# A change to a kernel

A Trainium2 kernel in raw Bass. Each change is traced through the code before it is run; then its result is given, and at the end why.

## The inputs

From the reference program:

~~~python
D_MODEL = 1024
BATCH = 1
SEQ = 512
DEPTH = 1
RET_HEADS = 4
RET_DK = 64
RET_DV = 128
RET_CHUNK = 128
DSA_HEADS = 8
DSA_KV_HEADS = 2
DSA_HD = 64
IDX_HEADS = 8
IDX_HD = 64
TOPK_MAX = 256
Q_BLOCK = 128
N_EXPERTS = 32
TOP_K = 4
D_EXPERT = D_MODEL
SWIGLU_LIMIT = 7.0
SWIGLU_ALPHA = 1.702
MOE_BLOCK = 128
EPS = 1e-6
RET_W = RET_HEADS * RET_DV
DSA_W = DSA_HEADS * DSA_HD
MIX_W = RET_W + DSA_W
IN_SPLITS = (RET_HEADS * RET_DK,
             RET_HEADS * RET_DK,
             RET_W,
             RET_W,
             DSA_HEADS * DSA_HD,
             DSA_KV_HEADS * DSA_HD,
             DSA_KV_HEADS * DSA_HD,
             IDX_HEADS * IDX_HD,
             IDX_HD,
             IDX_HEADS)
IN_COLS = sum(IN_SPLITS)
kernel_name = 'hybrid_retention_dsa_moe_layer'
_drawn_inputs = setup_inputs
def setup_inputs(seed: int = 0) -> dict:
    key = jax.random.key(seed)
    ks = jax.random.split(key, 16)
    f32 = jnp.float32
    def nrm(k, shape, scale):
        return jax.random.normal(k, shape, f32) * scale
    return {
        'x': nrm(ks[0], (BATCH, SEQ, D_MODEL), 1.0),
        'c': nrm(ks[1], (BATCH, D_MODEL), 1.0),
        'ada_w': nrm(ks[2], (DEPTH, D_MODEL, 6 * D_MODEL), 0.5 * D_MODEL ** -0.5),
        'ada_b': nrm(ks[3], (DEPTH, 6 * D_MODEL), 0.02),
        'norm1_g': 1.0 + nrm(ks[4], (DEPTH, D_MODEL), 0.02),
        'w_in': nrm(ks[5], (DEPTH, D_MODEL, IN_COLS), D_MODEL ** -0.5),
        'mix_scale': 1.0 + nrm(ks[6], (DEPTH, MIX_W), 0.02),
        'w_o': nrm(ks[7], (DEPTH, MIX_W, D_MODEL), MIX_W ** -0.5),
        'norm2_g': 1.0 + nrm(ks[8], (DEPTH, D_MODEL), 0.02),
        'router_w': nrm(ks[9], (DEPTH, D_MODEL, N_EXPERTS), D_MODEL ** -0.5),
        'router_b': nrm(ks[10], (DEPTH, N_EXPERTS), 0.01),
        'w_gu': nrm(ks[11], (DEPTH, N_EXPERTS, D_MODEL, 2 * D_EXPERT), D_MODEL ** -0.5),
        'b_gu': nrm(ks[12], (DEPTH, N_EXPERTS, 2 * D_EXPERT), 0.01),
        'w_down': nrm(ks[13], (DEPTH, N_EXPERTS, D_EXPERT, D_MODEL), D_EXPERT ** -0.5),
        'b_down': nrm(ks[14], (DEPTH, N_EXPERTS, D_MODEL), 0.01),
        'final_g': 1.0 + nrm(ks[15], (D_MODEL,), 0.02),
    }
def setup_inputs(seed=0):
    import zlib
    import numpy as np
    out = dict(_drawn_inputs(seed))
    spreads = {}
    factors = {'norm1_g': 3.105,
     'mix_scale': 6.937,
     'norm2_g': 11.527,
     'router_b': 21.462,
     'b_gu': 43.538,
     'b_down': 180.167,
     'final_g': 22.802}
    for name, (base, spread) in spreads.items():
        noise = np.random.default_rng([zlib.crc32(name.encode()), seed]).standard_normal(out[name].shape)
        drawn = base * np.exp(spread * noise) if base else spread * noise
        out[name] = __import__('jax').numpy.asarray(drawn.astype(out[name].dtype))
    for name, factor in factors.items():
        out[name] = (out[name] * factor).astype(out[name].dtype)
    return out
~~~

## The kernel

This version passes the check below. Parts that the changes do not touch are left out, as marked.

~~~python
import math
from contextlib import ExitStack
import numpy as np
import concourse.bass as bass
from concourse import mybir
ALU = mybir.AluOpType
ACT = mybir.ActivationFunctionType
AX = mybir.AxisListType
F32 = mybir.dt.float32
F32R = mybir.dt.float32r
BF16 = mybir.dt.bfloat16
I32 = mybir.dt.int32
U32 = mybir.dt.uint32
P = 128
D = 1024
S = 512
T = S // P
# ... lines 18 to 23 left out
E = 32
K = 4
# ... lines 26 to 28 left out
CAP = P
BLOCKS = S // CAP
OVER = (S * K) // (CAP + 1)
ITEMS = E + OVER
# ... lines 33 to 37 left out
SLOT = 2048
SLOTS = 6
# ... lines 40 to 42 left out
GU, DN = 8, 4
CHUNKS = GU + DN
PARTS = 4
HALF = SLOT // 2
AHEAD = 4
# ... lines 48 to 70 left out
KEY_COLS = HD + IH
def parts_through(h):
# ... lines 73 to 79 stand in the diff
H_DVE = 5
def build(nc, x, c, ada_w, ada_b, norm1_g, w_in, mix_scale, w_o, norm2_g, router_w, router_b,
# ... lines 82 to 85 left out
    w_gu, b_gu, w_down, b_down = w_gu[0], b_gu[0], w_down[0], b_down[0]
    xn2_dram = nc.dram_tensor("xn2_rows", (S, D), F32, kind="Internal").ap()
# ... lines 88 to 93 stand in the diff
        def sb(name, shape, dt=F32):
            return ctx.enter_context(nc.sbuf_tensor(name, shape, dt))
        def sem(name):
            return ctx.enter_context(nc.semaphore(name))
        banks = ctx.enter_context(nc.psum_tensor("bank", [P, 4096], F32))
        bank = [banks[:, 512 * i:512 * i + 512] for i in range(8)]
        ring = sb("ring", [P, SLOTS * SLOT])
        xs = sb("xs", [P, T, D])
# ... lines 102 to 104 left out
        def view(at, *dims):
            n = int(np.prod(dims))
            assert at + n <= AREA, (at, dims)
            v = area[:, at:at + n]
            if len(dims) == 2:
                v = v.rearrange("p (a b) -> p a b", a=dims[0])
            if len(dims) == 3:
                v = v.rearrange("p (a b c) -> p a b c", a=dims[0], b=dims[1])
            return v
# ... lines 114 to 142 left out
        xn2 = view(0, T, D)
        rw = view(4096, KD, E)
        lgt = view(4352, T, E)
        isq = view(11264, 2 * K, P)
        isl = view(12288, 2 * K, P)
# ... lines 148 to 150 left out
        xg = view(16384, D)
        xgT = view(4608, KD, P)
        uc = view(11264, D)
        ys = view(12288, D)
        sg = view(13312, D)
        act = view(17408, D)
        g2_row = view(9216, D)
# ... lines 158 to 164 stand in the diff
        dist = sb("dist", [P, S])
        future = sb("future", [P, S])
        iota_p = dist[:, 0:P]
        after = dist[:, P:2 * P]
        vec_in = view(0, P)[0:72, :]
        eid = sb("eid", [P, 1])
        tok4 = sb("tok4", [P, T * K])
# ... lines 172 to 193 left out
        gates = sb("gates", [P, T, K])
# ... lines 195 to 199 left out
        over_i = sb("over_i", [1, 17], I32)
# ... lines 201 to 206 left out
        e_hi = sb("e_hi", [P, PARTS, SLOT], F32R)
        tail_at = area_at + (nc.sbuf_base - area_at) % 512
        e_lo_at = [nc.sbuf_base, nc.sbuf_base + 4 * SLOT, tail_at, tail_at + 4 * SLOT]
        e_lo = [nc.alloc_sbuf_tensor_at(f"e_lo{n}", [P, SLOT], F32R, offset=at) for n, at in enumerate(e_lo_at)]
# ... lines 211 to 215 left out
        ring_more = sb("ring_more", [P, 2 * SLOT])
# ... lines 217 to 220 left out
            ro = hT[:, 0:4, :].rearrange("p t (h e) -> p t h e", h=RH)
# ... lines 222 to 234 stand in the diff
        dstf, empty = routes[:, 1536:1584], routes[:, 1584:1632]
        dst_i, tok_i = routes[:, 1632:1680].bitcast(I32), routes[:, 1680:1736].bitcast(I32)
# ... lines 237 to 241 left out
        hi_ready, lo_ready, chunk_used = sem("hi_ready"), sem("lo_ready"), sem("chunk_used")
# ... lines 243 to 279 left out
        tables_ready, bias_in, bias_stored = sem("tables_ready"), sem("bias_in"), sem("bias_stored")
# ... lines 281 to 289 stand in the diff
        all_scattered = sem("all_scattered")
        last_rows_in = sem("last_rows_in")
        y_in = [sem(f"y_in{t}") for t in range(T)]
        gates_ready, gates_stored, gate_in = sem("gates_ready"), sem("gates_stored"), sem("gate_in")
        sum_stored, aidx_ready = sem("sum_stored"), sem("aidx_ready")
        last_root, out_ready, out_done = sem("last_root"), sem("out_ready"), sem("out_done")
        def slot(n):
            s = n % SLOTS
            return ring[:, s * SLOT:(s + 1) * SLOT]
# ... lines 299 to 331 left out
            def at(self, c):
                return self.n0 + c
# ... lines 334 to 338 left out
        class Later:
            def __init__(self, i):
                self.i = i
            def at(self, c):
                return self.i * CHUNKS + (c - DN)
            def raw_slot(self, c):
                return c % SLOTS
            def landed(self, c):
                s = c % SLOTS
                return raw_in[s], self.i * 32 + 16 * (c // SLOTS + (1 if s >= 4 else 0))
        def rows_of(t):
            rows = ring[:, t * K * D:(t + 1) * K * D] if t < T - 1 else ring_more[:]
# ... lines 351 to 355 left out
        def _(sp):
            sp.dma_start(cs[:], c.rearrange("o (p k) -> p (o k)", p=P)).then_inc(small_in, 16)
            sp.dma_start(vec_in[0:48, :], ada_b.rearrange("o (j p) -> (o j) p", p=P)).then_inc(small_in, 16)
            sp.dma_start(vec_in[48:56, :], norm1_g.rearrange("o (j p) -> (o j) p", p=P)).then_inc(small_in, 16)
            sp.dma_start(vec_in[56:64, :], norm2_g.rearrange("o (j p) -> (o j) p", p=P)).then_inc(small_in, 16)
            sp.dma_start(vec_in[64:72, :], mix_scale.rearrange("o (j p) -> (o j) p", p=P)).then_inc(small_in, 16)
            for t in range(T):
                sp.dma_start(xs[:, t, :], x[t * P:(t + 1) * P, :]).then_inc(x_in[t], 16)
            def load(n, dst, src):
                sp.dma_start(dst, src).then_inc(landed[n % SLOTS], 16)
# ... lines 366 to 369 left out
            def slot_free(n):
                which = SEQUENCE[n]
                if which == "A":
                    sp.wait_ge(ada_used, LOAD_A.index(n) + 1)
                elif which == "B":
                    sp.wait_ge(rest_used, LOAD_B.index(n) + 1)
                elif which == "W":
                    sp.wait_ge(w_lo_ready, parts_through(2 * LOAD_W.index(n) + 1))
# ... lines 378 to 408 left out
            def gu_chunk(period, c, e):
                s = period.raw_slot(c)
                sp.dma_start(raw(s), w_gu[e, c * P:(c + 1) * P, :]).then_inc(raw_in[s], 16)
            def down_chunk(period, c, q, e):
                s = period.raw_slot(c)
                src = w_down[e, 2 * q * P:(2 * q + 2) * P, :].rearrange("(p k) n -> p k n", k=2)
                sp.dma_start(raw(s).rearrange("p (k n) -> p k n", k=2), src).then_inc(raw_in[s], 16)
            def raw_free(period, c):
                sp.wait_ge(lo_ready, period.at(c) - (SLOTS - 1))
            def up_bias(e):
                for g in range(4):
                    sp.dma_start(bias_g[32 * g:32 * g + 3, :], bias_g_dram[g, e, :, :]).then_inc(g_rows_in, 16)
            def opening(i, e):
                period = Opening(i)
                for c in range(GU):
                    if c == 6:
                        if i == 0:
                            sp.wait_ge(bias_stored, 16)
                        else:
                            sp.wait_ge(chunk_used, period.at(0) - (CHUNKS - 1))
# ... lines 429 to 431 left out
                    elif c == 0:
                        sp.wait_ge(rest_used, 2 * KD)
                    elif 2 <= c < 5:
                        sp.wait_ge(wo_used, c - 1)
                    elif c == 5:
                        sp.wait_ge(dve_full, D_["o31"] + 1)
# ... lines 438 to 448 left out
            def closing(i, e_before):
                period = Later(i)
                for q in range(DN):
                    raw_free(period, q)
                    down_chunk(period, q, q, e_before)
            sp.wait_ge(act_taken, A_RV + 2 * T)
            for g in range(4):
                rows = slice(32 * g, 32 * g + 32)
                sp.dma_start(b_raw[rows, 0:512], b_gu[:, 512 * g:512 * g + 512]).then_inc(bias_in, 16)
            opening(0, 0)
# ... lines 459 to 464 stand in the diff
                e_first = sp.value_load(over_i[0:1, 0:1], min_val=0, max_val=E - 1)
                opening(E, e_first)
                with sp.Fori(E + 1, ITEMS) as i:
                    e = sp.value_load(over_i[0:1, bass.ds(i - E, 1)], min_val=0, max_val=E - 1)
                    e_before = sp.value_load(over_i[0:1, bass.ds(i - (E + 1), 1)], min_val=0, max_val=E - 1)
# ... lines 470 to 475 stand in the diff
            for n in range(2 * T):
                t, cols = n // 2, half_cols(n)
                sp.wait_ge(out_ready, n + 1)
                sp.dma_start(out[t * P:(t + 1) * P, cols], xs[:, t, cols]).then_inc(out_done, 16)
            sp.wait_ge(out_done, 16 * 2 * T)
        @block.gpsimd
        def _(pool):
            steps = [0]
            def done(ins):
                steps[0] += 1
                ins.then_inc(pool_step, 1)
                pool.wait_ge(pool_step, steps[0])
            done(nc.gpsimd.memset(ones[:], 1.0))
            done(nc.gpsimd.memset(epsc[:], EPS))
            done(nc.gpsimd.memset(future[:], 0.0))
# ... lines 491 to 507 left out
            for g in range(4):
                at = (2 * D, 2 * D + 512, 5 * D, 5 * D + 512)[g]
# ... lines 510 to 519 left out
            done(nc.gpsimd.affine_select(out=after, in_=ones[:], compare_op=ALU.is_gt, fill=0.0, base=0,
                                         pattern=[[1, P]], channel_multiplier=-1))
# ... lines 522 to 527 stand in the diff
                pool.dma_start(g_dram[g // 2:g // 2 + 1, (g % 2) * 512:(g % 2) * 512 + 512],
                               g_vals[32 * g:32 * g + 1, :]).then_inc(g_stored, 16)
# ... lines 530 to 537 left out
            for g in range(4):
                pool.dma_start(b_down_cols[32 * g:32 * g + 32, :],
                               b_down[:, 256 * g:256 * g + 256]).then_inc(b_down_in, 16)
            pool.wait_ge(bias_in, 16 * 4)
            done(nc.gpsimd.tensor_scalar(b_raw[64:128, :], b_raw[64:128, :], 1.0, None, ALU.add))
# ... lines 543 to 549 left out
            pool.dma_start(g2_row, g_dram[1].partition_broadcast(P)).then_inc(last_rows_in, 16)
            pool.dma_start(fg_row, final_g.partition_broadcast(P)).then_inc(last_rows_in, 16)
            for t in range(T):
# ... lines 553 to 555 left out
                pool.dma_start(sum_dram[t * P:(t + 1) * P, :], xs[:, t, :]).then_inc(sum_stored, 16)
            pool.wait_ge(xn2_stored, 16 * T)
            last_token, last_row = pool.to_reg(S - 1), pool.to_reg(S * K - 1)
            def gather():
                pool.indirect_dma_start(out=xg, out_offset=None, in_=xn2_dram,
                                        in_offset=bass.IndirectOffsetOnAxis(ap=gidx[:, 0:1], axis=0),
                                        bounds_check=last_token, oob_is_err=False).then_inc(gathered, 16)
            done(nc.gpsimd.memset(tok_i[:, 48:56], 0))
            pool.wait_ge(b_down_in, 64)
            pool.wait_ge(last_rows_in, 32)
            for g in range(4):
                rows = slice(32 * g, 32 * g + 32)
# ... lines 568 to 573 stand in the diff
                gather()
                pool.sem_clear(gidx_ready)
            pool.wait_ge(lists_ready, 1)
            take_rows(slice(1, 2))
            def bring(i, after):
# ... lines 579 to 601 stand in the diff
                if i is 1:
                    bring(1, slice(3, 4))
                    store(1, slice(0, 1))
                    return
                after, before = pool.snap(i + 2), pool.snap(i - 1)
                bring(i, bass.ds(after, 1))
                store(i, bass.ds(before, 1))
            def closing(i):
                store(i, slice(i - 1, i))
                pool.wait_ge(scattered, i * 16)
            opening(0)
            pool.wait_ge(gates_ready, 1)
            pool.dma_start(gate_dram.rearrange("(t p k) o -> p t (k o)", t=T, k=K), gates[:]).then_inc(gates_stored, 16)
            pool.wait_ge(gates_stored, 16)
            pool.wait_ge(sum_stored, 16 * T)
# ... lines 617 to 626 stand in the diff
                    steady(i)
                closing(ITEMS)
            nc.gpsimd.memset(sidx[:], 0).then_inc(all_scattered, 1)
        @block.scalar
        def _(a):
            steps = [0]
            def done(ins):
                steps[0] += 1
                ins.then_inc(act_step, 1)
                a.wait_ge(act_step, steps[0])
            def copy(dst, src, scale=1.0):
                return nc.scalar.activation(dst, src, ACT.Copy, scale=scale)
# ... lines 639 to 646 left out
            copy(nmax[:, 0, 0:1], ident[:, 0:1]).then_inc(y_ready, 1)
            nc.scalar.activation(rt[:, 0:T], ss[:, 0:T], ACT.Sqrt, scale=1.0 / D, bias=epsc[:]).then_inc(rms_root, 1)
            a.wait_ge(rms_inv, 1)
            for t in range(T):
                copy(xn[:, t, :], xs[:, t, :], ri[:, t:t + 1]).then_inc(xn_ready, 1)
            j = A_VEC
            a.wait_ge(act_full, j + 1)
            copy(vecT[:], abank(j)[:, 0:72]).then_inc(act_taken, 1)
            def w_hi_part(h):
# ... lines 656 to 662 left out
                copy(split_half(w_hi, h), w_half(h)).then_inc(w_hi_ready, 1)
            w_hi_part(0)
            a.wait_ge(affine_ready, 1)
            for k in range(KD):
# ... lines 667 to 670 left out
                else:
                    affine(h_whole[k], hbank(k)[:], a1[:, k:k + 1], modA[:, k:k + 1]).then_inc(act_taken, 1)
                    a.wait_ge(act_taken, j + 1)
                    copy(h_hi[:, k, :], h_whole[k]).then_inc(h_hi_ready, 1)
            for h in range(2, AHEAD):
                w_hi_part(h)
            def take(j, dst, scale=1.0, src=None):
                a.wait_ge(act_full, j + 1)
                copy(dst, abank(j)[:] if src is None else src, scale).then_inc(act_taken, 1)
            a.wait_ge(act_full, A_IK + 1)
            copy(ikT[0:HD, :], abank(A_IK)[0:HD, :]).then_inc(key_copied, 1)
            copy(iwT, abank(A_IK)[HD:KEY_COLS, :]).then_inc(act_taken, 1)
# ... lines 683 to 711 left out
            def rows_out_of_bank(half):
                a.wait_ge(rest_used, KD * (half + 1))
                copy(mrow[:, half, :], bank[7][:]).then_inc(mrow_ready, 1)
# ... lines 715 to 769 left out
            def retention_out(k):
                j = A_MIX + k
                a.wait_ge(act_full, j + 1)
                copy(hT[:, k, :], abank(j)[:], vecT[:, 64 + k:65 + k]).then_inc(act_taken, 1)
# ... lines 774 to 785 left out
            def normal(t):
# ... lines 787 to 791 left out
                copy(xn2[:, t, :], xs[:, t, :], ri[:, t:t + 1]).then_inc(xn2_ready, 1)
# ... lines 793 to 802 left out
            def hi(period, c):
                a.wait_ge(*period.landed(c))
                if period.i is not first or c >= PARTS:
                    a.wait_ge(chunk_used, period.at(c) - (PARTS - 1))
                copy(e_hi[:, c % PARTS, :], raw(period.raw_slot(c))).then_inc(hi_ready, 1)
# ... lines 808 to 818 left out
            def x_parts(i):
                for half in range(2):
# ... lines 821 to 827 left out
                    copy(x_hi[:, 4 * half:4 * half + 4, :], xgT[:, 4 * half:4 * half + 4, :]).then_inc(xhi_ready, 1)
# ... lines 829 to 833 left out
            def glu(i, full):
                a.wait_ge(chunk_used, full)
                nc.scalar.activation(sg, banks[:, 0:1024], ACT.Gelu_apprx_sigmoid).then_inc(glu_ready, 1)
# ... lines 837 to 853 left out
            def last_steady():
# ... lines 855 to 862 left out
                for half in range(2):
                    a.wait_ge(at_full, 2 * E + (half - 1))
                    copy(x_hi[:, 4 * half:4 * half + 4, :],
# ... lines 866 to 868 left out
            def closing(i):
                act_parts(i)
# ... lines 871 to 874 left out
            nc.scalar.activation(gates[:], dgate[:], ACT.Exp).then_inc(gate_exp, 1)
            opening(0)
# ... lines 877 to 885 stand in the diff
                    hi(Opening(E), c)
                opening(E)
# ... lines 888 to 898 stand in the diff
        @block.tensor
        def _(pe):
# ... lines 901 to 912 left out
            pe.transpose(abank(A_VEC)[:, 0:72], vec_in, ident[0:72, 0:72]).then_inc(act_full, 1)
# ... lines 914 to 1004 left out
            def by_token(o, h, t):
                pair, rows = slice(h % AHEAD, h % AHEAD + 2), slice(t * P, (t + 1) * P)
# ... lines 1007 to 1200 left out
            def table_turned():
                pe.wait_ge(table_in, 1)
                pe.transpose(bank[5][:, 0:P], tabT, ident[:]).then_inc(table_full, 1)
# ... lines 1204 to 1232 left out
            def gate_up(period):
# ... lines 1234 to 1239 left out
                for b in range(4):
                    rows = slice(32 * b, 32 * b + 3)
                    pe.matmul(bank[b][:], ones_b[rows, :], bias_g[rows, :], start=True, stop=False)
                for c in range(GU):
                    pe.wait_ge(lo_ready, period.at(c) + 1)
# ... lines 1245 to 1250 left out
                    mm.then_inc(chunk_used, 1)
                    if i is 0:
                        beside_first(c)
            def down(period, c0, between=None):
                i = period.i
                pe.wait_ge(y_ready, i)
                pe.wait_ge(alo_ready, i * 2)
                for n in range(DN):
                    c = c0 + n
                    pe.wait_ge(lo_ready, period.at(c) + 1)
                    for k in range(2):
                        kk = 2 * n + k
                        for q in range(2):
                            cols = slice(k * D + q * 512, k * D + q * 512 + 512)
# ... lines 1265 to 1267 left out
                            mm = pe.matmul(bank[4 + q][:], act_lo[:, kk, :], hi, start=False, stop=(kk == KD - 1))
# ... lines 1269 to 1274 stand in the diff
                for c in range(DN):
                    pe.wait_ge(lo_ready, period.at(c) + 1)
                    for k in range(2):
                        kk = 2 * c + k
                        for q in range(2):
                            cols = slice(k * D + q * 512, k * D + q * 512 + 512)
                            hi, lo = e_hi[:, c % PARTS, cols], e_lo[c % PARTS][:, cols]
                            pe.matmul(bank[q][:], x_hi[:, kk, :], hi, start=(kk == 0), stop=False)
# ... lines 1283 to 1288 stand in the diff
                for half in range(2):
# ... lines 1290 to 1294 left out
            def steady(i):
                period = Later(i)
# ... lines 1297 to 1305 left out
            def last_act_turn():
# ... lines 1307 to 1309 left out
                for half in range(2):
                    for q in range(4):
                        mm = pe.transpose(bank[6 + half][:, q * P:(q + 1) * P],
                                          pairs[:, 2 * half + q // 2, q % 2, :], ident[:])
                    mm.then_inc(at_full, 1)
            def last_steady():
                period = Later(E - 1)
# ... lines 1317 to 1321 left out
            def closing(i):
                pe.wait_ge(act_ready, i)
                act_turn(i, 0)
                act_turn(i, 1)
                down(Later(i), 0)
            opening(0)
# ... lines 1328 to 1336 stand in the diff
                    pe.wait_ge(alo_ready, 2 * E + (half - 1))
                    x_turn(E, half)
                pe.wait_ge(y_ready, E + 1)
                opening(E)
# ... lines 1341 to 1369 stand in the diff
            def done(ins):
                steps[0] += 1
                ins.then_inc(dve_step, 1)
                v.wait_ge(dve_step, steps[0])
            tt, ts, stt = nc.vector.tensor_tensor, nc.vector.tensor_scalar, nc.vector.scalar_tensor_tensor
            v.wait_ge(csig_ready, 1)
            tt(sc_c[:], cs[:], csig[:], ALU.mult).then_inc(silu_ready, 1)
            v.wait_ge(rms_root, 1)
            nc.vector.reciprocal(ri[:, 0:T], rt[:, 0:T]).then_inc(rms_inv, 1)
            def w_lo_part(h):
                v.wait_ge(w_hi_ready, parts_through(h))
                tt(split_half(w_lo, h), w_half(h), split_half(w_hi, h).bitcast(F32),
# ... lines 1382 to 1389 left out
            stt(out=a1[:], in0=modA[:, 8:16], scalar=1.0, in1=vecT[:, 48:56], op0=ALU.add,
                op1=ALU.mult).then_inc(affine_ready, 1)
            v.wait_ge(affine_ready, 1)
            w_lo_part(0)
            for k in range(KD):
                if k < H_DVE:
                    v.wait_ge(act_taken, A_HT + k + 1)
                    ts(h_whole[k], hbank(k)[:], a1[:, k:k + 1], modA[:, k:k + 1], ALU.mult,
                       ALU.add).then_inc(h_copied, 1)
# ... lines 1399 to 1401 left out
                tt(h_lo[:, k, :], h_whole[k], h_hi[:, k, :].bitcast(F32), ALU.subtract).then_inc(h_lo_ready, 1)
            for h in range(2, 10):
                w_lo_part(h)
            for n in range(3 * IH):
# ... lines 1406 to 1409 left out
                stt(out=o, in0=rel[:, n % 3, 0:w], scalar=iw[:, t, h:h + 1],
                    in1=future[:, S - w:S] if h == 0 else o, op0=ALU.mult, op1=ALU.add).then_inc(rel_added, 1)
                v.wait_ge(rel_added, n + 1)
            def lo(period, c):
                v.wait_ge(hi_ready, period.at(c) + 1)
                tt(e_lo[c % PARTS][:], raw(period.raw_slot(c)), e_hi[:, c % PARTS, :].bitcast(F32),
                   ALU.subtract).then_inc(lo_ready, 1)
            def x_rest(i):
                for half in range(2):
                    v.wait_ge(xhi_ready, i * 2 + (half + 1))
                    at = slice(4 * half, 4 * half + 4)
                    tt(x_lo[:, at, :], xgT[:, at, :], x_hi[:, at, :].bitcast(F32), ALU.subtract).then_inc(xlo_ready, 1)
# ... lines 1422 to 1445 left out
            for t in range(T):
                v.wait_ge(rgsig_ready, t + 1)
                tt(rgs[:, t, :], dbank(D_RG + t)[:], rsig[:, t, :], ALU.mult).then_inc(dve_taken, 1)
            def gate_rows():
                v.wait_ge(g_bias_in, 64)
                v.wait_ge(mrow_ready, 3)
                for half in range(2):
                    at = slice(64 * half, 64 * half + 64)
                    tt(g_vals[at, :], mrow[at, half, :], g_vals[at, :], ALU.add).then_inc(g_ready, 1)
            v.wait_ge(decay_ready, RH)
            for h in range(RH):
# ... lines 1457 to 1460 left out
                for m in range(T):
                    j = D_RS + h * T + m
                    v.wait_ge(dve_full, j + 1)
                    tt(rs[:, h % 2, RS_AT[m]:RS_AT[m] + RS_W[m]], dbank(j)[:, 0:RS_W[m]],
                       decay[:, h, 0:RS_W[m]], ALU.mult).then_inc(dve_taken, 1)
# ... lines 1466 to 1516 left out
            def choose(t):
                j = D_[f"l{t}"]
                v.wait_ge(dve_full, j + 1)
                tt(lgt[:, t, :], dbank(j)[:, 0:E], rb[:], ALU.add).then_inc(dve_taken, 1)
# ... lines 1521 to 1527 left out
                nc.vector.tensor_reduce(hot32[:, t, :], o.rearrange("p k e -> p e k"), AX.X,
                                        ALU.add).then_inc(hot_ready, 1)
            def place(t):
# ... lines 1531 to 1533 left out
                tt(hotC, hot[:, c4, :], dbank(j)[:, 0:E].unsqueeze(1).broadcast_to((P, K, E)),
                   ALU.mult).then_inc(dve_taken, 1)
# ... lines 1536 to 1554 left out
            def first_places(t):
                done(nc.vector.tensor_copy(first_rank[:, t:t + 1], dbank(D_[f"c{t}"])[:, 0:1]))
                ts(first_slots[:, t, :], iota_p, first_rank[:, t:t + 1], hot32[:, t, 0:1], ALU.is_equal,
                   ALU.mult).then_inc(first_ready, 1)
# ... lines 1559 to 1589 left out
            tt(dgate[:], top8[:, :, 0:K], top8[:, :, 0:1].broadcast_to((P, T, K)), ALU.subtract).then_inc(gate_diff, 1)
# ... lines 1591 to 1610 left out
            done(nc.vector.tensor_reduce(pos[:], tab, AX.X, ALU.max))
            done(ts(flag[:], pos[:], 0.0, None, ALU.is_gt))
# ... lines 1613 to 1616 left out
            ts(sel16[:], iota_p[:, 0:16], pos[:, 0:1], flag[:, 0:1], ALU.is_equal, ALU.mult).then_inc(table_in, 1)
            lo(Opening(0), 7)
            v.wait_ge(gate_exp, 1)
# ... lines 1620 to 1633 stand in the diff
            lists(E, 48).then_inc(tables_ready, 1)
            v.wait_ge(last_rows_in, 32)
            def clip(i, full):
                v.wait_ge(chunk_used, full)
                ts(uc, banks[:, 1024:2048], LIMIT + 1.0, 1.0 - LIMIT, ALU.min, ALU.max).then_inc(up_ready, 1)
            def swiglu(i):
# ... lines 1640 to 1651 stand in the diff
                for c in range(PARTS if i else GU, GU):
                    lo(period, c)
# ... lines 1654 to 1658 left out
            def steady(i):
                period, after = Later(i), Later(i + 1)
# ... lines 1661 to 1663 left out
                for c in range(6, CHUNKS - 1):
# ... lines 1665 to 1672 left out
            def last_steady():
                i = E - 1
                period, after = Later(i), Later(i + 1)
# ... lines 1676 to 1678 left out
                for c in range(6, CHUNKS - 1):
                    lo(period, c)
                clip(i, period.at(GU))
                lo(period, CHUNKS - 1)
# ... lines 1683 to 1685 left out
                for half in range(2):
                    v.wait_ge(ahi_ready, 2 * E + (half - 1))
# ... lines 1688 to 1696 stand in the diff
                v.wait_ge(y_ready, i + 1)
            opening(0)
# ... lines 1699 to 1708 stand in the diff
                opening(E)
# ... lines 1710 to 1715 stand in the diff
                for n in (2 * t, 2 * t + 1):
# ... lines 1717 to 1733 stand in the diff
_OUTS = [((1, S, D), "float32")]
def kernel(**inputs):
# ... lines 1736 to 1739 left out
    for name in _INS:
        a = np.ascontiguousarray(inputs[name])
        arrays[f"in_{name}"] = a
        args.append(nc.dram_tensor(f"in_{name}", a.shape, mybir.dt.from_np(a.dtype), kind="ExternalInput").ap())
    for i, (shape, dtype) in enumerate(_OUTS):
        args.append(nc.dram_tensor(f"out_{i}", shape, mybir.dt.from_np(np.dtype(dtype)),
                                   kind="ExternalOutput").ap())
# ... lines 1747 to 1749 left out
~~~

## The check

Each version is built for the chip and then run in the instruction-level simulator with its race detector on. The run must end, and the outputs must be finite and agree with the reference within bounds. A version can fail by a data race, a semaphore race, a deadlock, NaN or inf, wrong values, a read of memory that it has not written, or a refusal by the build. The simulator fills memory that was never written with NaN and refuses most reads of bytes that still belong to an earlier tile.

## Change 1, to the kernel above

~~~diff
--- before.py
+++ after.py
@@ -73,7 +73,7 @@
     return max(h, 1)
 PAIRS = [(q, 4 + (q ^ 1)) for q in range(4)]
 STEPS = 4 * T
-BIAS_BANKS = [0, 2, 6, 4]
+SUM_BANKS = [2, 4, 6, 0]
 TURN_LAG, VALUE_LAG = 3, 5
 RET_FROM = 5
 SPLIT_EVERY = 3
@@ -88,6 +88,7 @@
     g_dram = nc.dram_tensor("g_rows", (2, D), F32, kind="Internal").ap()
     sum_dram = nc.dram_tensor("sum_rows", (S, D), F32, kind="Internal").ap()
     bias_g_dram = nc.dram_tensor("bias_g_parts", (4, E, 3, 512), BF16, kind="Internal").ap()
+    b_rows_dram = nc.dram_tensor("b_rows_parts", (4, E, 256), F32, kind="Internal").ap()
     gate_dram = nc.dram_tensor("gate_rows", (S * K, 1), F32, kind="Internal").ap()
     ctx = ExitStack()
     with ctx:
@@ -158,7 +159,7 @@
         fg_row = view(10240, D)
         bias_g = view(14336, 256).bitcast(BF16)
         b_down_cols = view(14592, 256)
-        gate_t = view(13312, T, P)
+        one_hot, ys_last = view(17408, T, P), uc
         ones_b = view(15104, P // 2).bitcast(BF16)
         ident = sb("ident", [P, P])
         ones = sb("ones", [P, P])
@@ -222,13 +223,15 @@
         x_hi = sb("x_hi", [P, KD, P], F32R)
         x_lo = sb("x_lo", [P, KD, P], F32R)
         routes = sb("routes", [P, 1736])
-        hot_rows = routes[:, 0:512]
+        gate_t = routes[:, 0:128]
+        b_rows = ring[:, 4 * SLOT:4 * SLOT + D]
+        last_token_of = routes[:, 768:773]
         hot = routes[:, 0:512].rearrange("p (n e) -> p n e", e=E)
         gate_of = routes[:, 640:768].rearrange("p (t e) -> p t e", e=E)
-        gate_4 = routes[:, 0:512].rearrange("p (t g e) -> p t g e", t=T, g=4)
+        gate_rows = routes[:, 640:768]
         hotC = routes[:, 512:640].rearrange("p (n e) -> p n e", e=E)
         hot32 = routes[:, 1024:1152].rearrange("p (t e) -> p t e", e=E)
-        gate = future[:, 65:66]
+        gate, gate_last = future[:, 65:66], future[:, 67:68]
         aidx = future[:, 66:67].bitcast(U32)
         tabT = routes[:, 1280:1408]
         tab = routes[:, 1408:1536]
@@ -281,9 +284,11 @@
         gidx_ready, gathered = sem("gidx_ready"), sem("gathered")
         sidx_ready, scattered = sem("sidx_ready"), sem("scattered")
         g_rows_in = sem("g_rows_in")
-        b_down_in, b_down_ready, gate_4_ready = sem("b_down_in"), sem("b_down_ready"), sem("gate_4_ready")
+        b_rows_stored, b_rows_in = sem("b_rows_stored"), sem("b_rows_in")
+        one_hot_cleared = sem("one_hot_cleared")
+        b_down_in, b_down_ready, gate_of_ready = sem("b_down_in"), sem("b_down_ready"), sem("gate_of_ready")
         rows_left, gate_t_full, gate_t_ready = sem("rows_left"), sem("gate_t_full"), sem("gate_t_ready")
-        bias_half_full, bias_sum_full, bias_added = sem("bias_half_full"), sem("bias_sum_full"), sem("bias_added")
+        sum_full, rows_added = sem("sum_full"), sem("rows_added")
         xt_full, xt_taken, at_full = sem("xt_full"), sem("xt_taken"), sem("at_full")
         ahi_ready, alo_ready = sem("ahi_ready"), sem("alo_ready")
         up_ready, glu_ready, act_ready, y_ready = sem("up_ready"), sem("glu_ready"), sem("act_ready"), sem("y_ready")
@@ -459,6 +464,8 @@
             with sp.Fori(1, E) as i:
                 steady(i, i, i - 1)
             closing(E, E - 1)
+            sp.wait_ge(lo_ready, Later(E).at(0))
+            sp.wait_ge(b_rows_stored, 16)
             sp.wait_ge(tables_ready, 1)
             n_over = sp.value_load(over_i[0:1, 16:17], min_val=0, max_val=OVER)
             with sp.If(n_over > 0):
@@ -470,6 +477,10 @@
                     steady(i, e, e_before)
                 e_last = sp.value_load(over_i[0:1, OVER - 1:OVER], min_val=0, max_val=E - 1)
                 closing(ITEMS, e_last)
+                sp.wait_ge(lo_ready, Later(ITEMS).at(0))
+            for t in range(T):
+                sp.dma_start(b_rows[32 * t:32 * t + 32, :].rearrange("e (g n) -> e g n", g=4),
+                             b_rows_dram.rearrange("g e n -> e g n")).then_inc(b_rows_in, 16)
             sp.wait_ge(all_scattered, 1)
             for t in range(T):
                 sp.dma_start(xs[:, t, :], sum_dram[t * P:(t + 1) * P, :]).then_inc(y_in[t], 16)
@@ -522,6 +533,7 @@
             done(nc.gpsimd.iota(iota_p, pattern=[[1, P]], base=0, channel_multiplier=0,
                                 allow_small_or_imprecise_dtypes=True))
             done(nc.gpsimd.memset(gate, 0.0))
+            done(nc.gpsimd.memset(gate_last, 0.0))
             nc.gpsimd.memset(flag[0:32, :], 0.0).then_inc(late_consts, 1)
             pool.wait_ge(g_ready, 2)
             for g in range(4):
@@ -568,6 +580,7 @@
                 nc.gpsimd.tensor_tensor(b_down_cols[rows, :], b_down_cols[rows, :], g2_row[rows, 256 * g:256 * g + 256],
                                         ALU.mult).then_inc(b_down_ready, 1)
                 pool.wait_ge(b_down_ready, g + 1)
+            pool.dma_start(b_rows_dram.rearrange("g e n -> (g e) n"), b_down_cols).then_inc(b_rows_stored, 16)
             def take_rows(nxt):
                 pool.tensor_copy(gidx[:].bitcast(I32), tok_i[:, nxt]).then_inc(gidx_ready, 1)
                 pool.wait_ge(gidx_ready, 1)
@@ -579,23 +592,30 @@
                 pool.wait_ge(xt_full, i * 2 + 4)
                 pool.wait_ge(gathered, i * 16 + 16)
                 take_rows(after)
-            def store(i, before):
+            def load_gates(before, into):
                 pool.tensor_copy(sidx[:].bitcast(I32), dst_i[:, before]).then_inc(sidx_ready, 1)
                 pool.wait_ge(sidx_ready, 1)
-                pool.indirect_dma_start(out=gate, out_offset=None, in_=gate_dram,
+                pool.indirect_dma_start(out=into, out_offset=None, in_=gate_dram,
                                         in_offset=bass.IndirectOffsetOnAxis(ap=sidx[:, 0:1], axis=0),
                                         bounds_check=last_row, oob_is_err=False).then_inc(gate_in, 16)
                 pool.sem_clear(sidx_ready)
-                pool.wait_ge(y_ready, i + 1)
+            def add_rows(i, before, rows, early=False):
+                if not early:
+                    pool.wait_ge(y_ready, i + 1)
                 if i is not 1:
                     pool.wait_ge(scattered, (i - 1) * 16)
                 pool.tensor_copy(aidx.bitcast(I32), tok_i[:, before]).then_inc(aidx_ready, 1)
+                if early:
+                    pool.wait_ge(y_ready, i + 1)
                 pool.wait_ge(aidx_ready, 1)
                 pool.indirect_dma_start(out=sum_dram,
                                         out_offset=bass.IndirectOffsetOnAxis(ap=aidx[:, 0:1], axis=0),
-                                        in_=ys, in_offset=None, bounds_check=last_token, oob_is_err=False,
+                                        in_=rows, in_offset=None, bounds_check=last_token, oob_is_err=False,
                                         compute_op=ALU.add).then_inc(scattered, 16)
                 pool.sem_clear(aidx_ready)
+            def store(i, before):
+                load_gates(before, gate)
+                add_rows(i, before, ys)
             def opening(i):
                 bring(i, slice(i + 2, i + 3))
             def steady(i):
@@ -617,10 +637,15 @@
             steady(1)
             with pool.Fori(2, E - 1) as i:
                 steady(i)
-            store(E - 1, slice(E - 2, E - 1))
-            closing(E)
             n_over = pool.value_load(over_i[0:1, 16:17], min_val=0, max_val=OVER)
+            load_gates(slice(E - 2, E - 1), gate)
+            pool.wait_ge(gate_in, (E - 1) * 16)
+            load_gates(slice(E - 1, E), gate_last)
+            add_rows(E - 1, slice(E - 2, E - 1), ys, early=True)
+            pool.wait_ge(scattered, (E - 1) * 16)
             with pool.If(n_over > 0):
+                add_rows(E, slice(E - 1, E), ys_last)
+                pool.wait_ge(scattered, E * 16)
                 bring(E - 1, slice(E + 1, E + 2))
                 opening(E)
                 with pool.Fori(E + 1, ITEMS) as i:
@@ -877,9 +902,11 @@
             a.wait_ge(tables_ready, 1)
             with a.Fori(1, E - 1) as i:
                 steady(i)
+            n_over = a.value_load(over_i[0:1, 16:17], min_val=0, max_val=OVER)
             last_steady()
+            a.wait_ge(gate_t_full, 1)
+            copy(gate_t, bank[6][:, 0:P]).then_inc(gate_t_ready, 1)
             first = None
-            n_over = a.value_load(over_i[0:1, 16:17], min_val=0, max_val=OVER)
             with a.If(n_over > 0):
                 x_parts(E)
                 for c in range(PARTS):
@@ -888,11 +915,9 @@
                 with a.Fori(E + 1, ITEMS) as i:
                     steady(i)
                 closing(ITEMS)
-            a.wait_ge(gate_t_full, 1)
-            copy(gate_t, bank[6].rearrange("p (t n) -> p t n", t=T)).then_inc(gate_t_ready, 1)
             nc.scalar.activation(nmax[:, 0, 0:1], epsc[:], ACT.Sqrt)
             for t in range(T):
-                a.wait_ge(bias_added, t + 1)
+                a.wait_ge(rows_added, t + 1)
                 done(nc.scalar.activation(rows_of(t)[:, 1, :], xs[:, t, :], ACT.Square, accum_out=ss[:, t:t + 1]))
                 nc.scalar.activation(rt[:, t:t + 1], ss[:, t:t + 1], ACT.Sqrt, scale=1.0 / D,
                                      bias=epsc[:]).then_inc(last_root, 1)
@@ -1269,6 +1294,9 @@
                     mm.then_inc(chunk_used, 1)
                     if between is not None and n == 2:
                         between()
+            def gate_turn():
+                pe.wait_ge(gate_of_ready, 1)
+                pe.transpose(bank[6][:, 0:P], gate_rows, ident[:]).then_inc(gate_t_full, 1)
             def last_down():
                 period = Later(E)
                 pe.wait_ge(alo_ready, 2 * E)
@@ -1283,6 +1311,8 @@
                             pe.matmul(bank[q][:], x_hi[:, kk, :], lo, start=False, stop=False)
                             mm = pe.matmul(bank[q][:], x_lo[:, kk, :], hi, start=False, stop=(kk == KD - 1))
                     mm.then_inc(chunk_used, 1)
+                    if c == 2:
+                        gate_turn()
             def opening(i):
                 gate_up(Opening(i))
                 pe.wait_ge(gathered, i * 16 + 16)
@@ -1328,9 +1358,9 @@
             pe.wait_ge(tables_ready, 1)
             with pe.Fori(1, E - 1) as i:
                 steady(i)
+            n_over = pe.value_load(over_i[0:1, 16:17], min_val=0, max_val=OVER)
             last_steady()
             last_down()
-            n_over = pe.value_load(over_i[0:1, 16:17], min_val=0, max_val=OVER)
             with pe.If(n_over > 0):
                 pe.wait_ge(gathered, E * 16)
                 for half in range(2):
@@ -1341,29 +1371,29 @@
                 with pe.Fori(E + 1, ITEMS) as i:
                     steady(i)
                 closing(ITEMS)
-            pe.wait_ge(gate_4_ready, 1)
-            for t in range(T):
-                mm = pe.transpose(bank[6][:, t * P:(t + 1) * P], hot_rows[:, t * P:(t + 1) * P], ident[:])
-            mm.then_inc(gate_t_full, 1)
+                pe.wait_ge(y_ready, ITEMS + 1)
             pe.wait_ge(gate_t_ready, 1)
-            pe.wait_ge(b_down_ready, 4)
+            pe.wait_ge(b_rows_in, 64)
+            pe.wait_ge(y_ready, E)
+            def bias_sum(t, half):
+                rows = slice(32 * t, 32 * t + 32)
+                return pe.matmul(bank[SUM_BANKS[t] + half][:], gate_t[rows, :],
+                                 b_rows[rows, half * 512:half * 512 + 512], start=True, stop=False)
+            for half in range(2):
+                for t in range(T - 1):
+                    bias_sum(t, half)
             pe.wait_ge(rows_left, 1)
-            def bias_sums(t, groups):
-                for g in groups:
-                    rows, b = slice(32 * g, 32 * g + 32), BIAS_BANKS[t] + g // 2
-                    mm = pe.matmul(bank[b][:, (g % 2) * 256:(g % 2) * 256 + 256], gate_t[rows, t, :],
-                                   b_down_cols[rows, :], start=True, stop=True)
-                return mm
-            bias_sums(0, (0, 2)).then_inc(bias_half_full, 1)
-            bias_sums(1, (1, 3)).then_inc(bias_half_full, 1)
-            pe.wait_ge(bias_half_full, 2)
-            bias_sums(0, (1, 3)).then_inc(bias_sum_full, 1)
-            bias_sums(1, (0, 2)).then_inc(bias_sum_full, 1)
-            bias_sums(2, (0, 2)).then_inc(bias_half_full, 1)
-            bias_sums(3, (1, 3)).then_inc(bias_half_full, 1)
-            pe.wait_ge(bias_half_full, 4)
-            bias_sums(2, (1, 3)).then_inc(bias_sum_full, 1)
-            bias_sums(3, (0, 2)).then_inc(bias_sum_full, 1)
+            def last_rows(t):
+                for half in range(2):
+                    mm = pe.matmul(bank[SUM_BANKS[t] + half][:], one_hot[:, t, :],
+                                   ys_last[:, half * 512:half * 512 + 512], start=False, stop=True)
+                mm.then_inc(sum_full, 1)
+            last_rows(0)
+            last_rows(1)
+            bias_sum(T - 1, 0)
+            bias_sum(T - 1, 1)
+            last_rows(2)
+            last_rows(3)
         @block.vector
         def _(v):
             steps = [0]
@@ -1620,14 +1650,6 @@
             done(nc.vector.tensor_reduce(ss[:, 0:T], gates[:], AX.X, ALU.add))
             done(nc.vector.reciprocal(ri[:, 0:T], ss[:, 0:T]))
             tt(gates[:], gates[:], ri[:, 0:T].unsqueeze(2).broadcast_to((P, T, K)), ALU.mult).then_inc(gates_ready, 1)
-            v.wait_ge(gates_ready, 1)
-            done(tt(hot, hot, gates.rearrange("p t k -> p (t k)").unsqueeze(2).broadcast_to((P, T * K, E)), ALU.mult))
-            for t in range(T):
-                done(nc.vector.tensor_reduce(gate_of[:, t, :], hot[:, t * K:(t + 1) * K, :].rearrange("p k e -> p e k"),
-                                             AX.X, ALU.add))
-            for t in range(T):
-                o = nc.vector.tensor_copy(gate_4[:, t, :, :], gate_of[:, t, :].unsqueeze(1).broadcast_to((P, 4, E)))
-            o.then_inc(gate_4_ready, 1)
             v.wait_ge(table_full, 3)
             done(nc.vector.tensor_copy(dstf[:, E:48], bank[4][:, 0:16]))
             done(nc.vector.tensor_copy(over_i[:], bank[4][0:1, 32:49]))
@@ -1640,12 +1662,18 @@
                 v.wait_ge(up_ready, i + 1)
                 v.wait_ge(glu_ready, i + 1)
                 stt(out=act, in0=sg, scalar=GLU_TOP, in1=uc, op0=ALU.min, op1=ALU.mult).then_inc(act_ready, 1)
-            def rows_out(i, full, down_banks=banks[:, 2048:3072]):
+            def last_rows_out():
+                v.wait_ge(chunk_used, E * CHUNKS)
+                v.wait_ge(gate_in, E * 16)
+                stt(out=ys_last, in0=banks[:, 0:1024], scalar=gate_last, in1=g2_row, op0=ALU.mult,
+                    op1=ALU.mult).then_inc(y_ready, 1)
+                v.wait_ge(y_ready, E + 1)
+            def rows_out(i, full):
                 v.wait_ge(chunk_used, full)
                 v.wait_ge(gate_in, i * 16)
                 if i is not 1:
                     v.wait_ge(scattered, (i - 1) * 16)
-                stt(out=ys, in0=down_banks, scalar=gate, in1=g2_row, op0=ALU.mult,
+                stt(out=ys, in0=banks[:, 2048:3072], scalar=gate, in1=g2_row, op0=ALU.mult,
                     op1=ALU.mult).then_inc(y_ready, 1)
             def opening(i):
                 period, after = Opening(i), Later(i + 1)
@@ -1688,9 +1716,23 @@
                     at = slice(4 * half, 4 * half + 4)
                     tt(x_lo[:, at, :], bank[6 + half].rearrange("p (k n) -> p k n", k=4),
                        x_hi[:, at, :].bitcast(F32), ALU.subtract).then_inc(alo_ready, 1)
+                rows_out(i, i * CHUNKS + 8)
                 lo(after, 2)
-                rows_out(i, i * CHUNKS + 8)
                 lo(after, 3)
+            def gate_sums():
+                v.wait_ge(gates_ready, 1)
+                done(tt(hot, hot, gates.rearrange("p t k -> p (t k)").unsqueeze(2).broadcast_to((P, T * K, E)),
+                        ALU.mult))
+                for t in range(T):
+                    o = nc.vector.tensor_reduce(gate_of[:, t, :],
+                                                hot[:, t * K:(t + 1) * K, :].rearrange("p k e -> p e k"), AX.X, ALU.add)
+                o.then_inc(gate_of_ready, 1)
+            def last_one_hot():
+                done(nc.vector.tensor_copy(last_token_of[:, 4:5], tok_i[:, E - 1:E]))
+                for t in range(T):
+                    done(ts(last_token_of[:, t:t + 1], last_token_of[:, 4:5], -float(P * t), None, ALU.add))
+                for t in range(T):
+                    ts(one_hot[:, t, :], iota_p, last_token_of[:, t:t + 1], None, ALU.is_equal)
             def closing(i):
                 act_rest(i)
                 rows_out(i, i * CHUNKS)
@@ -1699,10 +1741,13 @@
             steady(1)
             with v.Fori(2, E - 1) as i:
                 steady(i)
+            n_over = v.value_load(over_i[0:1, 16:17], min_val=0, max_val=OVER)
             last_steady()
-            rows_out(E, E * CHUNKS, banks[:, 0:1024])
-            n_over = v.value_load(over_i[0:1, 16:17], min_val=0, max_val=OVER)
+            gate_sums()
+            last_one_hot()
+            last_rows_out()
             with v.If(n_over > 0):
+                v.wait_ge(scattered, E * 16)
                 x_rest(E)
                 for c in range(PARTS):
                     lo(Opening(E), c)
@@ -1710,6 +1755,8 @@
                 with v.Fori(E + 1, ITEMS) as i:
                     steady(i)
                 closing(ITEMS)
+                nc.vector.memset(one_hot, 0.0).then_inc(one_hot_cleared, 1)
+                v.wait_ge(one_hot_cleared, 1)
             def final(t):
                 v.wait_ge(last_root, t + 1)
                 done(nc.vector.reciprocal(ri[:, t:t + 1], rt[:, t:t + 1]))
@@ -1717,17 +1764,17 @@
                     o = xs[:, t, half_cols(n)]
                     stt(out=o, in0=o, scalar=ri[:, t:t + 1], in1=fg_row[:, half_cols(n)], op0=ALU.mult,
                         op1=ALU.mult).then_inc(out_ready, 1)
-            def add_bias(t):
+            def add_rows_of(t):
                 v.wait_ge(y_in[t], 16)
-                v.wait_ge(bias_sum_full, t + 1)
-                at = 512 * BIAS_BANKS[t]
-                tt(xs[:, t, :], xs[:, t, :], banks[:, at:at + 1024], ALU.add).then_inc(bias_added, 1)
+                v.wait_ge(sum_full, t + 1)
+                at = 512 * SUM_BANKS[t]
+                tt(xs[:, t, :], xs[:, t, :], banks[:, at:at + 1024], ALU.add).then_inc(rows_added, 1)
             nc.vector.memset(flag[:], 0.0).then_inc(rows_left, 1)
-            add_bias(0)
+            add_rows_of(0)
             for t in range(T):
                 if t + 1 < T:
-                    add_bias(t + 1)
-                v.wait_ge(bias_added, t + 1)
+                    add_rows_of(t + 1)
+                v.wait_ge(rows_added, t + 1)
                 final(t)
 _INS = ["x", "c", "ada_w", "ada_b", "norm1_g", "w_in", "mix_scale", "w_o", "norm2_g", "router_w",
         "router_b", "w_gu", "b_gu", "w_down", "b_down", "final_g"]
~~~

### Trace

1. Hunks in order.
   - `BIAS_BANKS` becomes `SUM_BANKS = [2, 4, 6, 0]`.
   - New DRAM `b_rows_dram` (4, E, 256).
   - `gate_t` moves to `routes[:, 0:128]`. `one_hot` sits on `act` (17408..17920), `ys_last` is `uc`, `b_rows` is ring slot 4 (8192..9216).
   - New `last_token_of` is routes 768..773, `gate_rows` is routes 640..768, `gate_last` is `future[:, 67:68]`.
   - Semaphores are renamed and added.
   - SP loads `b_rows` four times.
   - Pool memsets `gate_last`, stores `b_rows_dram`, splits `store`, and scatters item E only when `n_over > 0`.
   - ACT copies bank 6 to `gate_t` earlier.
   - PE gets `gate_turn` inside `last_down`, then `bias_sum` and `last_rows` replace the quarter-column sums.
   - DVE moves the gate sums late, adds `last_one_hot` and `last_rows_out`, and moves `rows_out` ahead of `lo(after, 2)`.

2. Is slot 4 free when `b_rows` lands? `Later(E).at(0)` = 32*12 - 4 = 380. Slot 4 last holds c = 10 of period E-1, index 31*12 + 6 = 378, whose `lo` makes `lo_ready` 379. The wait for 380 covers it, and `lo` follows `hi`, so ACT's read is covered too. Closing chunks use slots 0..3. The later `Square` output for t = 2 starts at ring column 8192 + 1024 if `rows_of` keeps k outer (that line is left out), and it runs after `rows_added` 3, which follows the PE reads. Closed by `sp.wait_ge(lo_ready, Later(E).at(0))`.

3. Content of `b_rows`: `b_down_cols[32g+e, n]` holds `b_down[e, 256g+n]` times g2. The store uses `(g e) n` after `b_down_ready` 4. The load gives `[e, g, n]` on partitions 32t..32t+31, so each row is a whole 1024-column row of g2-scaled bias. SP waits `b_rows_stored` 16; four loads make `b_rows_in` 64, which PE awaits. Correct.

4. Counts at the end of the main run. `chunk_used` is 8 + 31*12 = 380 before `last_down`, 384 after, equal to `E * CHUNKS`. `y_ready` starts with ACT's 1; `rows_out(E-1)` makes it E and `last_rows_out` E+1. `gate_in` is 30*16 after `Fori(2, E - 1)`, 31*16 after the first `load_gates`, 32*16 after the second. The wait on `(E - 1) * 16` between them stops two gathers sharing the semaphore in flight. DVE's two waits therefore agree.

5. Does `gate_turn` at c == 2 deadlock? PE waits on `gate_of_ready`; DVE gives it after `rows_out(E-1)` and `lo(after, 3)`. `rows_out` needs `chunk_used` 380, reached before `last_down`, `gate_in` 31*16 and `scattered` 30*16, which Pool supplies after `y_ready` E-1. `hi` of index 383 needs `chunk_used` 383 - 3 = 380. Neither needs chunk 2. ACT's `hi` calls belong to its partly omitted `last_steady`, ahead of its `gate_t_full` wait. No cycle in the printed lines.

6. Bank 6 during the turn: its earlier readers are ACT's `x_hi` copy and DVE's `x_lo` subtraction. `pe.wait_ge(alo_ready, 2 * E)` opens `last_down`, and DVE's subtraction follows ACT through `ahi_ready`. Bank 6 is then read by ACT and rewritten only after `gate_t_ready`.

7. `hot` and `gate_of` now stay live until late. The old `gate_4` occupied 0..512 until the end, so no printed later user takes that range. `gate_t` overwrites `hot` after `gate_of_ready`, so after the reductions. `gate_rows` also names a DVE function, but that is local to the vector block; PE sees the outer slice. Any other users of routes 768..773 are left out.

8. `one_hot` over `act`: `last_steady` on DVE passed `ahi_ready` 2E, which followed `at_full` 2E, so PE's transposes of act are finished. `one_hot` writes carry no increment; the next DVE instructions are `last_rows_out`, with its own wait, and the `flag` memset giving `rows_left`. The Trainium skill's PSUM page calls VectorE's queue strict FIFO, and `v.wait_ge(y_ready, E + 1)` separates them from the `rows_left` memset. Operands: token minus 128t against 0..127, per-partition scalar; lhsT `[slot, token]` with `ys_last` `[slot, n]` gives the scatter sum. Unfilled entries: `gate_last` is zeroed first, so a skipped gather leaves 0.

9. Final PSUM groups. `bias_sum` for t = 0..2 starts banks 2,4,6 then 3,5,7 with K = 32 in row tile t. Banks 4,5 were read by `rows_out(E-1)`, covered by `pe.wait_ge(y_ready, E)`; banks 2,3 by an earlier clip on the same DVE queue. Banks 0,1 are read by `last_rows_out`, and `bias_sum(T - 1, ...)` comes after `rows_left`. Do a row tile and then a full-array matmul in one bank collide? The Trainium skill's PSUM page says row tiles of one mode must not write one bank at once; here the second matmul spans all rows. `gate_up` has the same shape of ones_b rows then full K. Each bank has one `start=True`, over 512 columns, so accumulation is right. DVE reads bank pair t only after `sum_full` t+1.

10. Pool, no-overflow path. After the second `load_gates`, Pool waits on y_ready E and `scattered` (E-1)*16, skips the If, then runs `nc.gpsimd.memset(sidx[:], 0)`. Is the second gate gather finished reading `sidx`? No Pool wait names `gate_in` E*16, and y_ready E needs only 31*16. The later scatter is a Pool-queue DMA. The Trainium skill's DMA page says SWDGE posts +1 from all 16 engines, and that each increment is strongly ordered behind every earlier write of that engine. The scatter's full count therefore follows the gather's writes, and so its use of the offsets. That closes it on the chip; whether the race detector grants that order is not printed. This is the weakest edge.

11. `aidx` rewritten in the early form: `scattered` (E-2)*16 precedes it, and y_ready E is awaited before the scatter reads `ys`. Closed. `over_i` read earlier on Pool comes after y_ready E-1, later than DVE's write of the table.

12. Overflow path: `add_rows(E)` scatters `ys_last`, DVE waits `scattered` E*16 before `uc` is reused, and `one_hot` is zeroed, so the PE term is 0 times finite values. PE's bank-6 reuse against ACT's `gate_t` copy shows no wait there. With 2048 picks over 32 experts (mean 64, capacity 128) and near-symmetric logits, that branch is probably not taken.

13. Weighing: values, counts and banks agree, and no cycle appears. The riskiest new access is the `sidx` memset behind the last gate gather, closed by `pool.wait_ge(scattered, (E - 1) * 16)` through strongly ordered increments. Should the detector not accept that, a data race would come first. The forecast is a pass with that reserve.

Verdict before the run: it passes the check (chance of passing: 66 in 100).

### Result

The version passed the check.

## Why change 1 passed

A near version deadlocked:

~~~text
DeadlockException: Deadlock detected!
simulate(): machine quiescent with 13 timeline(s) still parked — deadlock:
  Core 0: DVE waits for an instruction of its own.
  The program has branches, so an instruction said to be still to come may never run.
  Core 0: DVE is stuck at I-5844 (TensorScalarPtr, kernel.py:1763): dve_step (Sem140) is 172 and must be >= 173. DVE I-5851 (Reciprocal, kernel.py:1760) would add 1, but comes 5 instructions after this wait, on the same engine; 2 more instructions would add to it.
[cut]
~~~

From that version to this one:

~~~diff
--- before.py
+++ after.py
@@ -286,4 +286,5 @@
         g_rows_in = sem("g_rows_in")
         b_rows_stored, b_rows_in = sem("b_rows_stored"), sem("b_rows_in")
+        one_hot_cleared = sem("one_hot_cleared")
         b_down_in, b_down_ready, gate_of_ready = sem("b_down_in"), sem("b_down_ready"), sem("gate_of_ready")
         rows_left, gate_t_full, gate_t_ready = sem("rows_left"), sem("gate_t_full"), sem("gate_t_ready")
@@ -1755,5 +1756,6 @@
                     steady(i)
                 closing(ITEMS)
-                done(nc.vector.memset(one_hot, 0.0))
+                nc.vector.memset(one_hot, 0.0).then_inc(one_hot_cleared, 1)
+                v.wait_ge(one_hot_cleared, 1)
             def final(t):
                 v.wait_ge(last_root, t + 1)
~~~

The easiest place to break is the clearing of `one_hot` inside `with v.If(n_over > 0):`. The vector block's `done` counts in Python: `steps[0] += 1` happens whenever the code is traced, whether or not the chip takes the branch. Its increment of `dve_step` happens only if the instruction runs. A `done` inside the branch would make every later `done` wait one too high whenever the branch is skipped.

The near version had `done(nc.vector.memset(one_hot, 0.0))` there. Its run shows DVE stuck with `dve_step` at 172 where 173 is needed. The next instruction that would add to it, a `Reciprocal`, lies behind the wait on the same engine. That fits a skipped branch and, likely, the wait after the first reciprocal in `final`.

The passing version uses `.then_inc(one_hot_cleared, 1)` and `v.wait_ge(one_hot_cleared, 1)`. Both are inside the `If` on a semaphore of their own, so they run together or not at all and `steps[0]` stays equal to the increments. The rule comes from the code of `done`; the message confirms it. The new `done` calls in `gate_sums` and `last_one_hot` run unconditionally.

The trace in hindsight. The forecast was right, but the trace reached it without the place that broke the near version. Step 12 visits the overflow branch and notes that "`one_hot` is zeroed" without asking how that memset's completion is counted, or that `done` counts at trace time. Step 13 ranks the `sidx` memset as riskiest instead; the result settles that doubt for the simulator only.

Step 6's claim that bank 6 is rewritten only after `gate_t_ready` is not shown for the taken branch, where PE's `If` comes before that wait, as step 12 notes. The recount agrees: 380 and 384 for `chunk_used`, 379 against 380 for `lo_ready`, 32*16 for `gate_in`.

Step 12's bank-6 reuse rests on `x_turn`, which is left out, and its skipped branch was an estimate that the near run's count supports. Steps 2, 5 and 7 also lean on left-out lines. The taken branch is not run, as far as the messages show.

To carry over. When a change adds an instruction inside a runtime `If`, check whether its helper advances a Python counter that later waits use. A wait that needs an increment made only in a branch that may be skipped belongs under the same `If` condition, and no wait outside it may count on that increment; a semaphore of its own inside the branch, as here, keeps it so.
